# A change to a kernel

A Trainium2 kernel in Tile. Each change is traced through the code before it is run; then its result is given, and at the end why.

## The inputs

From the reference program:

~~~python
D_MODEL = 1024
BATCH = 1
SEQ = 1024
DEPTH = 2
CTX_LEN = 256
GRID_W = 64
Q_BLOCK = 128
ROPE_BASE = 10000.0
EPS = 1e-6
GQA_HEADS = 8
GQA_KV_HEADS = 2
GQA_HEAD_DIM = 64
MLA_HEADS = 8
MLA_Q_RANK = 256
MLA_KV_RANK = 128
MLA_NOPE_DIM = 64
MLA_ROPE_DIM = 32
MLA_V_DIM = 64
ATTN_WIDTH = GQA_HEADS * GQA_HEAD_DIM + MLA_HEADS * MLA_V_DIM
ATTN_SPLITS = (GQA_HEADS * GQA_HEAD_DIM, GQA_KV_HEADS * GQA_HEAD_DIM, GQA_KV_HEADS * GQA_HEAD_DIM,
               MLA_Q_RANK, MLA_KV_RANK, MLA_ROPE_DIM, ATTN_WIDTH)
ATTN_IN = (GQA_HEADS + 2 * GQA_KV_HEADS) * GQA_HEAD_DIM + MLA_Q_RANK + MLA_KV_RANK + MLA_ROPE_DIM + ATTN_WIDTH
HY_WIDTH = D_MODEL
HY_ORDER = 2
HY_SHORT = 3
HY_BANDS = 16
HY_EMB = 1 + 2 * HY_BANDS
HY_FFN = 64
HY_FAST_DECAY = 0.3
HY_SLOW_DECAY = 1.5
HY_DECAY_TARGET = 1e-2
kernel_name = "hybrid_gqa_mla_hyena_prefix_dit"
~~~

The reference program's inputs, by name, type and shape:

~~~text
x: float32 [1, 1024, 1024]
c: float32 [1, 1024]
ctx: float32 [1, 256, 1024]
c_ctx: float32 [1024]
ada_w: float32 [2, 1024, 3072]
ada_b: float32 [2, 3072]
norm_w: float32 [2, 1024]
attn_w_in: float32 [1, 1024, 2208]
attn_q_norm: float32 [1, 64]
attn_k_norm: float32 [1, 64]
mla_q_norm: float32 [1, 256]
mla_kv_norm: float32 [1, 128]
mla_w_uq: float32 [1, 256, 768]
mla_w_ukv: float32 [1, 128, 1024]
attn_w_out: float32 [1, 1024, 1024]
hy_w_in: float32 [1, 1024, 4096]
hy_conv_w: float32 [1, 3, 3072]
hy_conv_b: float32 [1, 3072]
hy_ffn_w1: float32 [1, 33, 64]
hy_ffn_b1: float32 [1, 64]
hy_ffn_w2: float32 [1, 64, 64]
hy_ffn_b2: float32 [1, 64]
hy_ffn_w3: float32 [1, 64, 4096]
hy_ffn_b3: float32 [1, 4096]
hy_freq: float32 [1, 64]
hy_skip: float32 [1, 2, 1024]
hy_w_out: float32 [1, 1024, 1024]
final_norm_w: float32 [1024]
~~~

## The kernel

This version passes the check below. Parts that the changes do not touch are left out, as marked.

~~~python
from contextlib import ExitStack
import numpy as np
import concourse.bass as bass
import concourse.tile as tile
from concourse import mybir
F32 = mybir.dt.float32
F32R = mybir.dt.float32r
AF = mybir.ActivationFunctionType
ALU = mybir.AluOpType
AX = mybir.AxisListType
PSUM = bass.MemoryType.PSUM
DRAM = bass.MemoryType.DRAM
P = 128
D = 1024
T = 1024
NT = 8
NC = 2
NK = 8
KEYS = 1280
EPS = 1e-6
SC_A = 64.0 ** -0.5
SC_M = 96.0 ** -0.5
PI_IN = 3.1415925
C1 = 6.28125
# ... lines 25 to 30 stand in the diff
    def __init__(self):
        self.now = 0.0
        self.live = []
        self.n = 0
    def add(self, prio, gen, delay=0.0):
        self.live.append([prio, self.n, gen, self.now + delay, None])
        self.n += 1
    def step(self, s):
        try:
            r = next(s[2])
        except StopIteration:
            self.live.remove(s)
            return
        if callable(r):
            s[4] = r
            s[3] = self.now
        else:
            self.now += r[0]
            s[3] = self.now + r[1]
    def run(self):
        while self.live:
            for s in self.live:
                if s[4] is not None and s[4]():
                    s[4] = None
                    s[3] = max(s[3], self.now)
            ok = [s for s in self.live if s[4] is None]
            if not ok:
                raise RuntimeError("streams wait for each other")
            go = [s for s in ok if s[3] <= self.now]
            if go:
                self.step(min(go, key=lambda s: s[:2]))
            else:
                self.now = min(s[3] for s in ok)
def mm3(nc, ps, lh, ll, rh, rl, start, stop):
    nc.tensor.matmul(ps, lh, rh, start=start, stop=False)
    nc.tensor.matmul(ps, lh, rl, start=False, stop=False)
    nc.tensor.matmul(ps, ll, rh, start=False, stop=stop)
def f(ap):
    return ap.bitcast(F32)
def backbone(tc, I, out, dbg=None):
    nc = tc.nc
    es = ExitStack()
    def pool(name, side="left", **k):
        return tc.tile_pool(name=name, bufs=1, side=side, reuse_waits="tile", **k)
    def dump(name, ap):
        if dbg is not None and name in dbg:
            nc.sync.dma_start(dbg[name], ap)
    psum = es.enter_context(tc.tile_pool(name="psum", bufs=1, space=PSUM))
    dram = es.enter_context(tc.tile_pool(name="dram", bufs=1, space=DRAM))
    cp = es.enter_context(pool("const"))
    cnt = [0]
    def nm(s):
        cnt[0] += 1
        return f"{s}_{cnt[0]}"
    def pw():
        return psum.tile([P, 1024], F32, tag="w", bufs=2, name=nm("pw"))
    psel = [0, "ttcv"]
    def pq():
        psel[0] = (psel[0] + 1) % len(psel[1])
        t = psel[1][psel[0]]
        return psum.tile([P, 512], F32, tag=t, bufs=2 if t == "t" else 1, name=nm("pq"))
    x1d = dram.tile([NT, P, D], F32, tag="x1d", name="x1d")
    Kd = dram.tile([2, NT, P, 2048], F32, tag="Kd", name="Kd")
    zd = dram.tile([NT, P, T], F32, tag="zd", name="zd")
    gbd = dram.tile([2, D], F32, tag="gbd", name="gbd")
    ident = cp.tile([P, P], F32, tag="ident", name="ident")
    ones = cp.tile([P, P], F32, tag="ones", name="ones")
    nc.vector.memset(ones, 1.0)
    eps = cp.tile([P, 1], F32, tag="eps", name="eps")
    nc.vector.memset(eps, EPS)
    def colvec(pl, src, n, name):
        t = pl.tile([P, n], F32, tag=name, name=name)
        nc.scalar.dma_start(t, src.rearrange("(k p) -> p k", p=P))
        return t
    def rstd_of(pl, ssq, n, d, name):
        s = pl.tile([P, n], F32, tag="rs_s", bufs=3, name=nm(name))
        nc.scalar.activation(s, ssq, AF.Sqrt, bias=eps, scale=1.0 / d)
        r = pl.tile([P, n], F32, tag="rs_r", bufs=4, name=nm(name))
        nc.vector.reciprocal(r, s)
# ... lines 110 to 113 left out
    def ada_layer(pl, layer, who, bufs):
        w = I["ada_w"][layer].rearrange("(p k) n -> p k n", k=NK)
        bT = pl.tile([P, 2, NK], F32, tag="adab", bufs=1, name=nm("adab"))
        for i in range(2):
            nc.sync.dma_start(bT[:, i], I["ada_b"][layer, i * D:(i + 1) * D].rearrange("(k p) -> p k", p=P))
        ps = psum.tile([P, 512], F32, tag="c", bufs=1, name=nm("pada"))
        wts = []
        def load():
            j = len(wts)
            if j < 2 * NK:
                wts.append(pl.tile([P, D], F32, tag="xt", bufs=bufs, name=nm("adaw")))
                nc.sync.dma_start(wts[j], w[:, j // 2, j % 2 * D:(j % 2 + 1) * D])
        for j in range(bufs - 1):
            load()
        yield 0, 2.5
        for j in range(2 * NK):
            load()
# ... lines 131 to 135 left out
        row = pl.tile([P, D], F32, tag="xt", bufs=bufs, name=nm("adar"))[:, :512]
        nc.vector.tensor_copy(row, ps)
        yield 0, 0.8
        ps = psum.tile([P, 512], F32, tag="c", bufs=1, name=nm("pada"))
        for j in range(4):
            nc.tensor.transpose(ps[:, j * P:(j + 1) * P], row[:, j * P:(j + 1) * P], ident)
        pv = ps.rearrange("p (j i r) -> p i j r", i=4, r=32)
        yield 0.43, 0.3
        for r, n_ in enumerate(who):
# ... lines 145 to 151 left out
            ada[n_, layer, "shift"], ada[n_, layer, "scale"] = sh, sc
        done.add(("ada", layer))
    def ada_gate(pl, layer, bufs):
        w = I["ada_w"][layer].rearrange("(p k) n -> p k n", k=NK)
        ps = psum.tile([P, 512], F32, tag="c", bufs=1, name=nm("pada"))
        wts = []
        def load():
            k = len(wts)
            if k < NK:
                wts.append(pl.tile([P, D], F32, tag="xt", bufs=bufs, name=nm("adaw")))
                nc.sync.dma_start(wts[k], w[:, k, 2 * D:3 * D])
        for k in range(bufs - 1):
            load()
        yield 0, 2.5
        for k in range(NK):
            load()
# ... lines 168 to 171 left out
        gb = pl.tile([P, D], F32, tag="xt", bufs=bufs, name=nm("adag"))[:, :512]
# ... lines 173 to 179 left out
    def modulate_T(pl, xr, hi, lo, t0, A, S):
        n = len(xr)
        W = n * P
        for k in range(NK):
            ps = pq()
            for i, t in enumerate(xr):
                nc.tensor.transpose(ps[:, i * P:(i + 1) * P], t[:, k * P:(k + 1) * P], ident)
            hv = hi[:, k, t0:t0 + W]
            nc.scalar.activation(hv, ps[:, :W], AF.Identity, bias=S[:, k:k + 1], scale=A[:, k:k + 1])
            raw = pl.tile([P, W], F32, tag="mraw", bufs=2, name=nm("mraw"))
            nc.vector.tensor_scalar(raw, ps[:, :W], A[:, k:k + 1], S[:, k:k + 1], ALU.mult, ALU.add)
            nc.gpsimd.tensor_tensor(lo[:, k, t0:t0 + W], raw, f(hv), ALU.subtract)
    def sum_sq(pl, xt, bufs=3):
        ssq = pl.tile([P, 1], F32, tag="ssq", bufs=4, name=nm("ssq"))
        xr = pl.tile([P, D], F32, tag="xr", bufs=bufs, name=nm("xr"))
        nc.scalar.activation(xr, xt, AF.Square, accum_out=ssq)
        return xr, rstd_of(pl, ssq, 1, D, "rx")
    def normalise(pl, xt, bufs=3):
        xr, r = sum_sq(pl, xt, bufs)
        nc.gpsimd.tensor_scalar(xr, xt, r, 0.0, ALU.mult, ALU.add)
# ... lines 200 to 202 left out
    h0h = hp.tile([P, NK, T], F32R, tag="h0h", name="h0h")
    h0l = hp.tile([P, NK, T], F32R, tag="h0l", name="h0l")
    phx = ExitStack()
    hxp = phx.enter_context(pool("hx", "right"))
    hxh = hxp.tile([P, NK, 256], F32R, tag="hxh", name="hxh")
    hxl = hxp.tile([P, NK, 256], F32R, tag="hxl", name="hxl")
# ... lines 209 to 218 left out
    FKc = fp.tile([P, P], F32, tag="FK", name="FKc")
    FBk = fp.tile([P, 16, P], F32, tag="FBk", name="FBk")
    tng = fp.tile([P, 16], F32, tag="tng", name="tng")
    CB = 256
    b4s = [fp.tile([34, CB], F32R, tag=f"b4{i}", name=f"b4{i}") for i in range(2)]
    coef = {}
    def coefs(p):
        if p >= NT:
# ... lines 227 to 229 left out
        w3r = fp.tile([P, CB], F32, tag="w3r", bufs=1, name=nm("w3r"))
        for h in range(2):
            nc.sync.dma_start(w3r[64 * h:64 * h + 64, :].rearrange("k (o c) -> k o c", o=2), w3v[h][:, :, c])
        b3r = fp.tile([2, CB], F32, tag="b3r", bufs=1, name=nm("b3r"))
        nc.sync.dma_start(b3r.rearrange("d (o c) -> d o c", o=2), I["hy_ffn_b3"][0].rearrange("(o d c) -> d o c", o=2, d=2)[:, :, c])
        dl = fp.tile([P, P], F32, tag="dlt", bufs=2, name=nm("dlt"))
        nc.sync.dma_start(dl, I["absd"][c].partition_broadcast(P))
        coef[p] = [w3r, b3r, dl]
    def split_coefs(p):
        w3r, b3r, dl = coef[p]
        w3h = fp.tile([P, CB], F32R, tag="w3h", bufs=2, name=nm("w3h"))
        w3l = fp.tile([P, CB], F32R, tag="w3l", bufs=2, name=nm("w3l"))
        nc.scalar.copy(w3h, w3r)
# ... lines 243 to 246 left out
        nc.scalar.copy(b4[0:2], b3r)
        nc.vector.tensor_tensor(b4[32:34], b3r, f(b4[0:2]), ALU.subtract)
        coef[p] = w3h, w3l, b4, dl
    def mlp():
# ... lines 251 to 273 left out
        nc.sync.dma_start(FKc, I["FK"])
        nc.sync.dma_start(ident, I["ident"])
# ... lines 276 to 293 left out
        for q in (1, 0):
            ps = pq()
# ... lines 296 to 303 left out
        nc.scalar.copy(ind, indr)
# ... lines 305 to 307 left out
        for q in (1, 0):
            ps = pq()
# ... lines 310 to 313 left out
        nc.sync.dma_start(FBk, I["FBk"])
        for q in (1, 0):
# ... lines 316 to 318 left out
            nc.scalar.copy(Hh[:, c], Hr[:, c])
# ... lines 320 to 322 left out
        fw_box.append(fw_es.enter_context(pool("filtw", "right")))
# ... lines 324 to 327 left out
    def gen(fw):
        steps = [(p, gq) for p in range(NT) for gq in range(3, -1, -1)]
        decs = {}
        def decay(i):
            if i < len(steps):
                p, gq = steps[i]
                decs[i] = fw.tile([P, 4, P], F32, tag="dec", bufs=2, name=nm("dec"))
                for j in range(4):
                    nc.scalar.activation(decs[i][:, j], coef[p][-1], AF.Exp,
                                         scale=tng[:, 4 * gq + j:4 * gq + j + 1])
        coefs(1)
        decay(0)
        for n, (p, gq) in enumerate(steps):
            if gq == 3:
# ... lines 342 to 344 left out
                aT = fw.tile([P, 16, CB], F32, tag="aT", bufs=2, name=nm("aT"))
                acc = fw.tile([P, 1024], F32, tag="kacc", bufs=1, name=nm("kacc"))
            ps = pw()
            for i in range(4):
                g = 4 * gq + i
                pv = ps[:, i * CB:(i + 1) * CB]
# ... lines 351 to 353 left out
            kn = fw.tile([P, 1024], F32, tag="kern", bufs=3, name=nm("kern"))
            nc.vector.tensor_tensor(kn.rearrange("p (g o c) -> p g o c", g=4, o=2), ps.rearrange("p (g o c) -> p g o c", g=4, o=2),
                                    decs.pop(n).unsqueeze(2).to_broadcast([P, 4, 2, P]), ALU.mult)
            decay(n + 1)
            if gq == 3:
                nc.scalar.activation(acc, kn, AF.Abs)
            else:
                ab = fw.tile([P, 1024], F32, tag="kabs", bufs=1, name=nm("kabs"))
                nc.scalar.activation(ab, kn, AF.Abs)
                nc.gpsimd.tensor_tensor(acc, acc, ab, ALU.add)
            if gq == 0:
                nc.gpsimd.tensor_tensor(acc[:, :512], acc[:, :512], acc[:, 512:], ALU.add)
                sums = fw.tile([P, CB], F32, tag="ksum", bufs=1, name=nm("ksum"))
                nc.gpsimd.tensor_tensor(sums, acc[:, :CB], acc[:, CB:2 * CB], ALU.add)
                S.add(6, tail(fw, p, aT, sums, kn), 2.0)
                coefs(p + 2)
                coef.pop(p)
            else:
                S.add(2, first_stage(aT, kn, 4 * gq), 6.0)
            if gq == 2 and p + 1 < NT:
                split_coefs(p + 1)
    def first_stage(aT, kn, g0):
# ... lines 376 to 383 stand in the diff
        def load(uc):
            au = fw.tile([P, 4, CB], F32, tag="au", bufs=2, name=nm("au"))
            for i in range(4):
                u = 4 * uc + i
                nc.sync.dma_start(au[:, i, :], aT[8 * u:8 * u + 8, :, :])
            aus[uc] = au
        yield lambda: p == 0 or ("B", p - 1) in done
        load(0)
        load(1)
        yield 0, 4.0
        pn = pq()
        nc.tensor.matmul(pn[:, :CB], ones, sums, start=True, stop=True)
        rn = fw.tile([P, CB], F32, tag="rn", bufs=2, name=nm("rn"))
        nc.vector.reciprocal(rn, pn[:, :CB])
        yield 0.43, 1.0
        for uc in range(4):
            au = aus.pop(uc)
            for j in range(2):
# ... lines 402 to 414 stand in the diff
    xsrcs = (("x", I["ctx"].rearrange("b (g m) d -> g m (b d)", m=P), NC),
             ("l", I["x"].rearrange("b (m g) d -> g m (b d)", g=NT), NT))
    def row_stats(ap):
        ssq = fp.tile([P, NC + NT], F32, tag="ssq", name="ssq")
        srcs = [src[t] for _, src, nt in xsrcs for t in range(nt)]
        xs = []
        def load():
            xt = ap.tile([P, D], F32, tag="xt", bufs=4, name=nm("xs"))
            nc.sync.dma_start(xt, srcs[len(xs)])
            xs.append(xt)
        for t in range(3):
            load()
        yield 0, 2.5
        for t in range(NC + NT):
            if len(xs) < NC + NT:
                load()
            nc.scalar.activation(xs[t], xs[t], AF.Square, accum_out=ssq[:, t:t + 1])
            yield 0, 1.5
        rr = fp.tile([P, NC + NT], F32, tag="rr", name="rr")
        nc.scalar.activation(rr, ssq, AF.Sqrt, bias=eps, scale=1.0 / D)
        nc.vector.reciprocal(rr, rr)
# ... lines 436 to 464 stand in the diff
            yield from ada_layer(ap, 0, ("l", "x"), 4)
            yield from row_stats(ap)
        with pool("xprep") as xp:
            yield from xprep(xp)
            yield from ada_layer(xp, 1, ("l",), 4)
            for i in range(2):
                yield from ada_gate(xp, i, 4)
    def filters():
        yield lambda: "mlp" in done
        yield from gen(fw_box[0])
    psel[1] = "ttv"
    S.add(-1, mlp(), 0)
    S.add(5, filters(), 0)
    S.add(7, tokens(), 0)
    with tc.manual_schedule(engines=ENG):
        S.run()
    psel[1] = "ttcv"
    fw_es.close()
    fp_es.close()
    if dbg is not None and "Kd" in dbg:
        nc.sync.dma_start(dbg["Kd"], Kd)
    ck_es = ExitStack()
    ckp = ck_es.enter_context(pool("ck"))
    ckh = ckp.tile([P, KEYS], F32R, tag="ckh", name="ckh")
    ckl = ckp.tile([P, KEYS], F32R, tag="ckl", name="ckl")
    kpe = ckp.tile([P, KEYS], F32R, tag="kpe", name="kpe")
    gt_es = ExitStack()
    gtp = gt_es.enter_context(pool("gate"))
    gT = gtp.tile([P, NK, T], F32, tag="gT", name="gT")
    pp_es = ExitStack()
    pp = pp_es.enter_context(pool("pout"))
    NKT = NC + NT
    pA = pp.tile([P, NKT, 288], F32, tag="pA", name="pA")
    pB = pp.tile([P, NKT, 128], F32, tag="pB", name="pB")
    pC = pp.tile([P, NT, 256], F32, tag="pC", name="pC")
    pD = pp.tile([P, NT, 512], F32, tag="pD", name="pD")
# ... lines 501 to 506 left out
    def evac(dst, src):
        flip[0] ^= 1
        if flip[0]:
            nc.scalar.copy(dst, src)
        else:
            nc.vector.tensor_copy(dst, src)
    def banks4():
        flip[0] ^= 1
        if flip[0]:
            return [pq() for _ in range(4)]
# ... lines 517 to 519 left out
    def load_half(ci, hf):
        w, cols, _ = chunks[ci]
# ... lines 522 to 525 left out
        W = 320
        wh = wp.tile([P, 4, W], F32R, tag="wh", bufs=3, name=nm("wh"))
        wl = wp.tile([P, 4, W], F32R, tag="wl", bufs=3, name=nm("wl"))
        for k in range(4):
# ... lines 530 to 532 left out
            nc.scalar.copy(wh[:, k, :w], r[:, :w])
            nc.gpsimd.tensor_tensor(wl[:, k, :w], r[:, :w], f(wh[:, k, :w]), ALU.subtract)
        halves[ci, hf] = (wh, wl)
    def in_chunks():
        load_half(0, 0)
        load_half(0, 1)
        for ci in range(4):
            w, _, outs = chunks[ci]
            tiles = ([("x", t) for t in range(NC)] if ci < 2 else []) + [("l", t) for t in range(NT)]
# ... lines 542 to 544 left out
            for gi, g in enumerate(groups):
                bk = banks4()
                for hf in range(2):
# ... lines 548 to 550 left out
                    for (who, t), ps in zip(g, bk):
                        hh, hl = (hxh, hxl) if who == "x" else (h0h, h0l)
# ... lines 553 to 556 left out
                        if hf == 1:
                            for dst, c0, at, n in outs:
                                if dst is pC and who == "x":
                                    continue
                                tt = t + NC if dst in (pA, pB) and who == "l" else t
# ... lines 562 to 567 left out
        yield from gates()
    def gates():
        with pool("wg") as wp:
            wt = {}
            def load(i):
                if i < 8:
                    r = wp.tile([P, NK, P], F32, tag="wr", bufs=2, name=nm("wr"))
                    nc.sync.dma_start(r, win[:, :, 1184 + i * P:1184 + (i + 1) * P])
                    wh = wp.tile([P, NK, P], F32R, tag="wh", bufs=2, name=nm("wh"))
                    wl = wp.tile([P, NK, P], F32R, tag="wl", bufs=2, name=nm("wl"))
                    nc.scalar.copy(wh, r)
                    nc.gpsimd.tensor_tensor(wl, r, f(wh), ALU.subtract)
                    wt[i] = wh, wl
            load(0)
            for i in range(8):
                load(i + 1)
                wh, wl = wt.pop(i)
                ps = pw()
                for hf in range(2):
                    c = slice(hf * 512, (hf + 1) * 512)
                    for k in range(NK):
                        mm3(nc, ps[:, c], wh[:, k], wl[:, k], h0h[:, k, c], h0l[:, k, c], k == 0, k == NK - 1)
# ... lines 590 to 595 left out
    def rope(rp, dst, x, n, h, C_, S_, hq):
        w = 4 * hq
        t1 = rp.tile([P, 1280], F32, tag="rt1", bufs=1, name=nm("rt1"))[:, :n * h * w].rearrange("p (t h e) -> p t h e", h=h, e=w)
        t2 = rp.tile([P, 1024], F32, tag="rt2", bufs=1, name=nm("rt2"))[:, :n * h * w].rearrange("p (t h e) -> p t h e", h=h, e=w)
        for hf in range(2):
            b_ = 2 * hq * hf
            for a_ in range(2):
                o_ = slice(b_ + a_ * hq, b_ + (a_ + 1) * hq)
                i_ = slice(b_ + (1 - a_) * hq, b_ + (2 - a_) * hq)
                nc.gpsimd.tensor_tensor(t2[:, :, :, o_], x[:, :, :, i_], S_[:, :, o_].unsqueeze(2).to_broadcast([P, n, h, hq]), ALU.mult)
        nc.vector.tensor_tensor(t1, x, C_.unsqueeze(2).to_broadcast([P, n, h, w]), ALU.mult)
        nc.vector.tensor_tensor(dst, t1, t2, ALU.add)
# ... lines 608 to 611 left out
    def elementwise():
        yield lambda: ("chunk", 1) in done
        rp = rp_es.enter_context(pool("rope", "right"))
        cs = rp.tile([P, 2, NT, 64], F32, tag="cs", name="cs")
        nc.sync.dma_start(cs[:, 0], I["cosA"])
        nc.sync.dma_start(cs[:, 1], I["sinA"])
        csK = rp.tile([P, 2, NT, 32], F32, tag="csK", name="csK")
# ... lines 619 to 629 left out
        tbk = rp.tile([P, 2, NT, 64], F32, tag="tbk", name="tbk")
        for a_ in range(2):
            nc.gpsimd.tensor_tensor(tbk[:, a_], cs[:, a_], wvs["k"][:, a_:a_ + 1].to_broadcast([P, NT, 64]), ALU.mult)
        for a_ in range(2):
            nc.gpsimd.tensor_tensor(cs[:, a_], cs[:, a_], wvs["q"][:, a_:a_ + 1].to_broadcast([P, NT, 64]), ALU.mult)
# ... lines 635 to 647 left out
        nc.scalar.activation(rk[:, 0:20], ss[:, 0:20], AF.Sqrt, bias=eps, scale=1.0 / 64)
        nc.scalar.activation(rk[:, 20:30], ss[:, 20:30], AF.Sqrt, bias=eps, scale=1.0 / 128)
        nc.vector.reciprocal(rk, rk)
        x4 = xk.rearrange("p t (h e) -> p t h e", e=64)
        r4 = rk[:, 0:20].rearrange("p (t h) -> p t h", h=2)
        nc.vector.tensor_tensor(x4, x4, r4.unsqueeze(3).to_broadcast([P, NKT, 2, 64]), ALU.mult)
        yield 0, 2.0
        nc.vector.tensor_tensor(pB, pB, rk[:, 20:30].unsqueeze(2).to_broadcast([P, NKT, 128]), ALU.mult)
        done.add("ckv")
        yield 0, 1.5
        nc.vector.tensor_tensor(x4[:, 0:2], x4[:, 0:2], wvs["k"][:, 0].unsqueeze(1).unsqueeze(1).to_broadcast([P, 2, 2, 64]), ALU.mult)
        rope(rp, x4[:, 2:], x4[:, 2:], NT, 2, tbk[:, 0], tbk[:, 1], 16)
        yield 0, 5.0
        xp_ = pA[:, 2:, 256:288].unsqueeze(2)
        rope(rp, xp_, xp_, NT, 1, csK[:, 0], csK[:, 1], 8)
# ... lines 663 to 677 left out
        nc.scalar.activation(r2[:, 0:64], ss2[:, 0:64], AF.Sqrt, bias=eps, scale=1.0 / 64)
        nc.scalar.activation(r2[:, 64:72], ss2[:, 64:72], AF.Sqrt, bias=eps, scale=1.0 / 256)
        nc.vector.reciprocal(r2, r2)
        yield 0, 0.5
        for tg in range(4):
            x4 = pD[:, 2 * tg:2 * tg + 2].rearrange("p t (h e) -> p t h e", e=64)
            r4 = r2[:, 16 * tg:16 * tg + 16].rearrange("p (t h) -> p t h", h=8)
            nc.vector.tensor_tensor(x4, x4, r4.unsqueeze(3).to_broadcast([P, 2, 8, 64]), ALU.mult)
# ... lines 686 to 688 left out
        for tg in range(2):
            nc.vector.tensor_tensor(pC[:, 4 * tg:4 * tg + 4], pC[:, 4 * tg:4 * tg + 4],
                                    r2[:, 64 + 4 * tg:68 + 4 * tg].unsqueeze(2).to_broadcast([P, 4, 256]), ALU.mult)
# ... lines 692 to 694 left out
    def latents():
        yield lambda: "ckv" in done and ("chunk", 3) in done
        yield 0, 2.0
        for t0, t1 in KB3:
            c = slice(t0 * P, t1 * P)
            W = (t1 - t0) * P
            ps = pq()
            for i in range(t0, t1):
                nc.tensor.transpose(ps[:, (i - t0) * P:(i - t0 + 1) * P], pB[:, i], ident)
            nc.scalar.copy(ckh[:, c], ps[:, :W])
# ... lines 705 to 708 left out
        for t0, t1 in KB3:
            c = slice(t0 * P, t1 * P)
            W = (t1 - t0) * P
            ps = pq()
            for i in range(t0, t1):
                nc.tensor.transpose(ps[0:32, (i - t0) * P:(i - t0 + 1) * P], pA[:, i, 256:288], ident)
            nc.scalar.copy(kpe[0:32, c], ps[0:32, :W])
# ... lines 716 to 740 left out
    Qa = [qtile("Qa") for _ in range(8)]
    QA, QB = {}, {}
    def stacks():
# ... lines 744 to 746 left out
        for t0, t1 in KB3:
            c = slice(t0 * P, t1 * P)
            W = (t1 - t0) * P
            ps = pq()
            for i in range(t0, t1):
                nc.tensor.transpose(ps[:, (i - t0) * P:(i - t0 + 1) * P], pA[:, i, 0:128], ident)
            for v in range(2):
                b_ = slice(64 * v, 64 * v + 64)
                nc.scalar.copy(K1[v][0:64, c], ps[b_, :W])
                nc.scalar.copy(K1[v][64:128, c], ps[b_, :W])
                nc.vector.tensor_tensor(K2[v][0:64, c], ps[b_, :W], f(K1[v][b_, c]), ALU.subtract)
            yield 0.43, 0
        for pr in range(4):
            for tg in range(2):
                c = slice(tg * 512, tg * 512 + 512)
                ps = pq()
                for i in range(4):
                    nc.tensor.transpose(ps[:, i * P:(i + 1) * P], pD[:, 4 * tg + i, pr * P:(pr + 1) * P], ident)
                stack_q(nc, ps, Qa[2 * pr], Qa[2 * pr + 1], c)
                yield 0.43, 0
        for tg in range(2):
            c = slice(tg * 512, tg * 512 + 512)
            for k in range(2):
                ps = pq()
                for i in range(4):
                    nc.tensor.transpose(ps[:, i * P:(i + 1) * P], pC[:, 4 * tg + i, k * P:(k + 1) * P], ident)
                nc.scalar.copy(cqh[:, k, c], ps)
                nc.vector.tensor_tensor(cql[:, k, c], ps, f(cqh[:, k, c]), ALU.subtract)
                yield 0.43, 0
    S.add(0, stacks(), 0)
    with tc.manual_schedule(engines=ENG):
        S.run()
    pp_es.close()
    pv2 = psum.tile([P, 512], F32, tag="v", bufs=1, name="pv2")
    s3 = [0]
    def p3():
        s3[0] = (s3[0] + 1) % 3
        return psum.tile([P, 512], F32, tag="ttc"[s3[0]], bufs=(2, 2, 1)[s3[0]], name=nm("p3"))
    ap_es = ExitStack()
    ap_ = ap_es.enter_context(pool("att"))
    Q2 = [ap_.tile([P, 512], F32R, tag=f"Q2{i}", name=f"Q2{i}") for i in range(2)]
    dneg = ap_.tile([4, 4], F32, tag="dneg", name="dneg")
    mq_es = ExitStack()
    mq = mq_es.enter_context(pool("mq", "right"))
    vm_es = ExitStack()
    box = {}
    def attention():
        for i in range(2):
            nc.gpsimd.memset(f(Q2[i][64:128]), 0.0)
        nc.gpsimd.tensor_scalar(dneg, ident[0:4, 0:4], -1.0, 0.0, ALU.mult, ALU.add)
        groups = [(k, h, q) for k in range(2) for h in range(8) for q in range(2)]
        def keys_of(kind, h):
            if kind == 0:
                v = h // 4
                return K1[v], Qa[h], lambda gi, cs: [(K1[v], Qa[h][:, cs]), (K2[v], Q2[gi % 2])]
            ka, kb, kc = box["K", h]
            return ka, QA[h], lambda gi, cs: [(kb, QB[h][:, cs]), (ka, QA[h][:, cs]), (kc, QA[h][:, cs])]
        mxs = {}
        def max_piece(gi, p):
            kind, h, q = groups[gi]
            K, Q, _ = keys_of(kind, h)
# ... lines 808 to 811 left out
            ps = p3()
# ... lines 813 to 819 left out
        def max_rows(gi):
# ... lines 821 to 823 left out
            ps = p3()
            nc.tensor.transpose(ps[0:4, 0:P], m4, ident)
            if kind == 0:
                b_ = 64 * (h % 2)
                nc.scalar.copy(Q2[gi % 2][0:64], f(Qa[h][b_:b_ + 64, cs]))
# ... lines 829 to 831 left out
            nc.vector.tensor_tensor(dst.rearrange("p (a q) -> p a q", q=P), ps[0:4, 0:P].unsqueeze(1).to_broadcast([4, 4, P]),
                                    dneg.unsqueeze(2).to_broadcast([4, 4, P]), ALU.mult)
# ... lines 834 to 854 left out
        def sums(gi):
            ps, a = pvs.pop(gi), accs.pop(gi)
            pr = p3()
            for i in range(4):
                nc.tensor.matmul(pr[32 * i:32 * i + 32, 0:P], ones[:, 0:32], a[:, i * P:(i + 1) * P], start=True, stop=True)
            Rs[gi] = ap_.tile([P, P], F32, tag="R", bufs=1, name=nm("R"))
            nc.vector.reciprocal(Rs[gi], pr[:, 0:P])
# ... lines 862 to 883 left out
        for gi, (kind, h, q) in enumerate(groups):
# ... lines 885 to 890 left out
            for s in range(5):
# ... lines 892 to 895 left out
                cost = 0
# ... lines 897 to 901 left out
                for j in range(2):
                    kt = 2 * s + j
                    for i, (l, r) in enumerate(passes):
                        nc.tensor.matmul(ps[:, 512 * j:512 * j + 512], l[:, kt * P:(kt + 1) * P], r,
                                         start=i == 0, stop=i == len(passes) - 1)
                        cost += 0.213
                    if j == 0 and nxt:
                        cost += max_piece(gi + 1, nxt[0])
# ... lines 910 to 912 left out
                nc.scalar.activation(PT, ps.rearrange("p (a q) -> p a q", q=512), AF.Exp, scale=SC_A if kind == 0 else SC_M)
                if nxt:
                    cost += max_piece(gi + 1, nxt[1])
                if later:
                    add(*later[-1])
                later.append((gi, s, PT, prev))
                prev = PT
                for j in range(2):
                    if old is not None:
                        pv(*old[:3], j)
                        cost += 0.46
                    if j == 0 and nxt:
                        cost += max_piece(gi + 1, nxt[2])
                if s == 4 and gi + 1 < 32:
                    max_rows(gi + 1)
                    cost += 0.1
                if s == 0 and gi > 1:
                    scale_out(gi - 2)
                if s == 2 and gi > 0:
                    sums(gi - 1)
                    cost += 0.3
                if s == 3 and gi > 0:
                    spread(gi - 1)
                    cost += 0.1
                yield cost, 0.02
# ... lines 938 to 944 left out
        sums(31)
# ... lines 946 to 950 left out
    def key_stack(h):
        ka, kb, kc = box["K", h]
        src = I["w_ukv"]
        wp = box["uk"]
        r = wp.tile([P, 64], F32, tag="ukr", bufs=1, name=nm("ukr"))
        nc.sync.dma_start(r, src[:, 64 * h:64 * h + 64])
# ... lines 957 to 960 left out
        nc.scalar.copy(wh, r)
        nc.vector.tensor_tensor(wl, r, f(wh), ALU.subtract)
        yield 0, 2.0
        for c0, w in ((0, 512), (512, 512), (1024, 256)):
            ps = p3()
            c = slice(c0, c0 + w)
            mm3(nc, ps[0:64, :w], wh, wl, ckh[:, c], ckl[:, c], True, True)
            nc.scalar.copy(ka[0:64, c], ps[0:64, :w])
            nc.vector.tensor_tensor(kc[0:64, c], ps[0:64, :w], f(ka[0:64, c]), ALU.subtract)
            nc.scalar.copy(kb[0:64, c], f(ka[0:64, c]))
            yield 3 * w / 2400, 0.5
        done.add(("K", h))
    def mla_prep():
# ... lines 974 to 983 left out
        def uq_split(r):
# ... lines 985 to 988 left out
            nc.scalar.copy(wh, r)
            nc.gpsimd.tensor_tensor(wl, r, f(wh), ALU.subtract)
            return wh, wl
        def mm_uq(wh, wl, hf):
            ps = p3()
# ... lines 994 to 1001 left out
        def nope(pr):
# ... lines 1003 to 1006 left out
            for hf in range(2):
                ps = mm_uq(wh, wl, hf)
                c = slice(hf * 512, hf * 512 + 512)
                for i in range(2):
                    b_ = slice(64 * i, 64 * i + 64)
                    A, B = QA[2 * pr + i], QB[2 * pr + i]
                    nc.scalar.copy(A[0:64, c], ps[b_])
                    nc.vector.tensor_tensor(B[0:64, c], ps[b_], f(A[0:64, c]), ALU.subtract)
                yield 1.28, 1.0
        def pe(j):
# ... lines 1017 to 1019 left out
            for r in rs:
                ws.append(uq_split(r))
                yield 0, 3.0
            for hf in range(2):
                c = slice(hf * 512, hf * 512 + 512)
                t = []
                for i, tb in enumerate(("cosM", "sinM")):
# ... lines 1027 to 1029 left out
                    t.append(ct)
# ... lines 1031 to 1036 left out
                nc.scalar.copy(ph_, t[0])
                nc.gpsimd.tensor_tensor(pl2, t[0], f(ph_), ALU.subtract)
                box["pe", j, hf] = ph_, pl2
        def pe_out(j, hs):
            for hf in range(2):
                c = slice(hf * 512, hf * 512 + 512)
                ph_, pl2 = box["pe", j, hf]
                for h in hs:
                    s_ = slice(32 * h, 32 * h + 32)
                    A, B = QA[4 * j + h], QB[4 * j + h]
                    nc.sync.dma_start(f(A[64:96, c]), f(ph_[s_]))
# ... lines 1048 to 1051 left out
        yield from pe(0)
        yield 0, 2.0
        pe_out(0, range(4))
        for pr in range(2):
            yield from nope(pr)
# ... lines 1057 to 1062 left out
        nc.scalar.copy(K1[0][64:96], f(kpe[0:32]))
        nc.scalar.copy(K2[0][64:96], f(kpe[0:32]))
        nc.scalar.copy(K2[0][96:128], f(kpe[32:64]))
# ... lines 1066 to 1068 left out
        yield from key_stack(0)
        yield from pe(1)
        yield 0, 2.0
        pe_out(1, range(2))
        yield from nope(2)
# ... lines 1074 to 1077 left out
        yield from nope(3)
# ... lines 1079 to 1089 left out
        nc.scalar.copy(uvh, r)
# ... lines 1091 to 1093 left out
        for kt in range(NKT):
            c = slice(kt * P, (kt + 1) * P)
            ps = p3()
# ... lines 1097 to 1104 left out
        nc.scalar.copy(K1[1][64:128], f(K1[0][64:128]))
        nc.scalar.copy(K2[1][64:128], f(K2[0][64:128]))
        nc.gpsimd.memset(f(kc1[64:128]), 0.0)
        yield from key_stack(1)
        for h in range(2, 8):
            yield lambda: ("end", 1, h - 2, 1) in done
            yield from key_stack(h)
    wo = []
    def out_weights():
        yield lambda: "Vm" in done
        wp = box["vp"]
        for k in range(NK):
            yield lambda: ("end", 1, k, 1) in done
            r = wp.tile([P, D], F32, tag="wor", bufs=1, name=nm("wor"))
            nc.sync.dma_start(r, I["attn_w_out"][0][k * P:(k + 1) * P, :])
            yield 0, 4.0
            wh, wl = qtile("woh"), qtile("wol")
            nc.scalar.copy(wh, r)
            yield 0, 1.0
            nc.gpsimd.tensor_tensor(wl, r, f(wh), ALU.subtract)
            wo.append((wh, wl))
    S.add(5, attention(), 0)
    S.add(3, mla_prep(), 0)
    S.add(4, out_weights(), 0)
    with tc.manual_schedule(engines=ENG):
        S.run()
    dump("og", gT)
    vm_es.close()
    kv_es.close()
    ap_es.close()
    h1_es = ExitStack()
    h1p = h1_es.enter_context(pool("h1", "right"))
    h1h = h1p.tile([P, NK, T], F32R, tag="h1h", name="h1h")
    h1l = h1p.tile([P, NK, T], F32R, tag="h1l", name="h1l")
    with pool("outp") as op:
        gb0 = ckp.tile([P, KEYS], F32, tag="kpe", bufs=1, name="gb0")[:, :D]
        nc.sync.dma_start(gb0, gbd[0].partition_broadcast(P))
        xsrc = I["x"].rearrange("b (m g) d -> g m (b d)", g=NT)
        spl, xrs = {}, {}
        def split_o(t):
            if t < NT:
                oh = op.tile([P, NK, P], F32R, tag="oh", bufs=2, name=nm("oh"))
                ol = op.tile([P, NK, P], F32R, tag="ol", bufs=2, name=nm("ol"))
                nc.scalar.copy(oh, gT[:, :, t * P:(t + 1) * P])
                nc.gpsimd.tensor_tensor(ol, gT[:, :, t * P:(t + 1) * P], f(oh), ALU.subtract)
                spl[t] = oh, ol
        def tail(t, ps):
            xt = ckp.tile([P, KEYS], F32, tag="ckh", bufs=1, name=nm("xt"))[:, :D]
            x1 = ckp.tile([P, KEYS], F32, tag="ckl", bufs=1, name=nm("x1"))[:, :D]
            nc.sync.dma_start(xt, xsrc[t])
            nc.vector.tensor_tensor(x1, ps, gb0, ALU.mult)
            nc.gpsimd.tensor_tensor(x1, x1, xt, ALU.add)
# ... lines 1157 to 1164 left out
            t0 = (t - 1) * P
            A, Sh = ada["l", 1, "scale"], ada["l", 1, "shift"]
            for k in range(NK):
                ps = pq()
                for i in range(2):
                    nc.tensor.transpose(ps[:, i * P:(i + 1) * P], xr[i][:, k * P:(k + 1) * P], ident)
                hv = h1h[:, k, t0:t0 + 256]
                nc.scalar.activation(hv, ps[:, :256], AF.Identity, bias=Sh[:, k:k + 1], scale=A[:, k:k + 1])
                raw = op.tile([P, 256], F32, tag="mraw", bufs=2, name=nm("mraw"))
                nc.vector.tensor_scalar(raw, ps[:, :256], A[:, k:k + 1], Sh[:, k:k + 1], ALU.mult, ALU.add)
                nc.gpsimd.tensor_tensor(h1l[:, k, t0:t0 + 256], raw, f(hv), ALU.subtract)
                yield 0.22, 0
            done.add(("tr", t // 2))
        def out_proj():
            split_o(0)
            for t in range(NT):
# ... lines 1181 to 1214 left out
    W_ = [[qtile(n_) for _ in range(2)] for n_ in ("wr", "wh", "wl")]
    U_ = [f(qtile("u")) for _ in range(2)]
    Z_ = [qrow("z") for _ in range(2)]
    U1_ = [qrow("u1") for _ in range(2)]
    U2_ = [f(qtile("u2")) for _ in range(3)]
    sg = f(qtile("sg"))
    z1 = yp.tile([P, NT, P], F32, tag="z1", name="z1")
    y2 = yp.tile([P, NT, P], F32, tag="y2", name="y2")
    k3 = lambda ap: ap.rearrange("p (k c) -> p k c", c=P)
    jobs = [(b, j) for b in range(NT) for j in range(4)]
    free = {"aT": 1, "mid": 1, "bT": 1, "ib": 1}
# ... lines 1226 to 1230 left out
    def w_split(j):
        if j < len(jobs):
            r, wh, wl = (w[j % 2] for w in W_)
            nc.scalar.copy(wh, f(r))
# ... lines 1235 to 1259 left out
    def finish(b, kind, ps):
# ... lines 1261 to 1267 left out
        nc.scalar.activation(u, ps, AF.Identity, bias=cw[:, 3, ct:ct + 1], scale=cw[:, 1, ct:ct + 1])
# ... lines 1269 to 1278 left out
        for q in range(2):
            ps = pq()
            for i in range(4):
                g = 4 * q + i
                nc.tensor.transpose(ps[:, i * P:(i + 1) * P], u[:, g * P:(g + 1) * P], ident)
            nc.scalar.copy(z[:, 4 * q:4 * q + 4, :], ps.rearrange("p (g c) -> p g c", c=P))
            yield 0.43, 0.8
        done.add((("z1", "z2")[kind], b))
    def conv(z, o, b):
        yield take("aT")
        free["aT"] -= 1
        aT = yp.tile([P, 16, P], F32, tag="caT", bufs=1, name=nm("caT"))
        for q in range(2):
            for p in range(2):
                ps = pq()
                nc.tensor.matmul(ps, FA[:, p], z[:, 4 * q:4 * q + 4, :].rearrange("p g c -> p (g c)"), start=True, stop=True)
                nc.scalar.copy(aT[:, 8 * p + 4 * q:8 * p + 4 * q + 4, :], ps.rearrange("p (g c) -> p g c", c=P))
# ... lines 1296 to 1299 left out
        Kv = Kd[o, b].rearrange("(k p) (u c) -> p k u c", k=2, c=P)
# ... lines 1301 to 1303 left out
        def load(uc):
            us = slice(4 * uc, 4 * uc + 4)
            au = yp.tile([P, 4, P], F32, tag="cau", bufs=2, name=nm("cau"))
            for i in range(4):
                u = 4 * uc + i
                nc.sync.dma_start(au[:, i, :], aT[8 * u:8 * u + 8, :, :])
            K = yp.tile([P, 2, 4, P], F32, tag="K", bufs=2, name=nm("K"))
            for h in range(2):
                nc.sync.dma_start(K[64 * h:64 * h + 64], Kv[:, :, us, :])
            if uc == 0:
                nc.sync.dma_start(K[64:65, 0, 0, :], Kd[o, b, 64:65, 0:P])
                nc.gpsimd.memset(K[0:1, 1, 0, :], 0.0)
                nc.gpsimd.memset(K[64:65, 1, 0, :], 0.0)
            nc.gpsimd.tensor_tensor(K[:, 0], K[:, 0], skp.unsqueeze(1).to_broadcast([P, 4, P]), ALU.add)
            aus[uc], Ks[uc] = au, K
        def spectrum(uc):
            au, K = aus.pop(uc), Ks.pop(uc)
            ps = pq()
            for i in range(4):
                nc.tensor.matmul(ps[:, i * P:(i + 1) * P], FB[:, 4 * uc + i, :], au[:, i, :], start=True, stop=True)
# ... lines 1324 to 1330 left out
            A1s[uc] = A1
        load(0)
        load(1)
        yield 0, 6.0
        for uc in range(5):
            if uc < 4:
                spectrum(uc)
                if uc < 2:
                    load(uc + 2)
                if uc == 1:
                    free["aT"] += 1
                yield 0.86, 2.2
            if uc == 0:
# ... lines 1344 to 1347 left out
            us = slice(4 * uc - 4, 4 * uc)
            A1 = A1s.pop(uc - 1)
            ps = pq()
            for i in range(4):
                nc.tensor.matmul(ps[:, i * P:(i + 1) * P], GB[:, 4 * uc - 4 + i, :], A1[:, i, :], start=True, stop=True)
            nc.scalar.copy(bT[:, us, :], ps.rearrange("p (u c) -> p u c", c=P))
# ... lines 1354 to 1358 left out
        for q in range(2):
# ... lines 1360 to 1364 left out
            ibs.append(ib)
# ... lines 1366 to 1369 left out
        for q in range(2):
            ps = pq()
# ... lines 1372 to 1377 left out
            else:
                nc.scalar.copy(y2[:, t, :], pv)
            yield 1.72, 3.5
        free["ib"] += 1
    def chain(b):
        yield lambda: ("z1", b) in done and (b == 0 or ("z", b - 1) in done)
        yield from conv(Z_[b % 2], 0, b)
        done.add(("u1", b))
        yield from conv(z1, 1, b)
        yield lambda: ("u2g", b) in done
        u2g = U2_[b % 3]
        for q in range(2):
            ps = pq()
            for i in range(4):
                nc.tensor.transpose(ps[:, i * P:(i + 1) * P], y2[:, 4 * q + i, :], ident)
# ... lines 1393 to 1398 left out
    for b in range(NT):
# ... lines 1400 to 1406 left out
    with pool("fin") as op:
        wo = []
        for k in range(NK):
            r = op.tile([P, D], F32, tag="wor", bufs=2, name=nm("wor"))
            nc.sync.dma_start(r, I["hy_w_out"][0][k * P:(k + 1) * P, :])
            wh, wl = qtile("woh"), qtile("wol")
            nc.scalar.copy(wh, r)
            nc.gpsimd.tensor_tensor(wl, r, f(wh), ALU.subtract)
            wo.append((wh, wl))
        gb1 = op.tile([P, D], F32, tag="gb", name="gb1")
        nc.sync.dma_start(gb1, gbd[1].partition_broadcast(P))
        fw = op.tile([P, D], F32, tag="fw", name="fw")
        nc.sync.dma_start(fw, I["final_norm_w"].partition_broadcast(P))
        zT = zd.rearrange("k p t -> p k t")
        osrc = out.rearrange("b (m g) d -> g m (b d)", g=NT)
        for t in range(NT):
# ... lines 1423 to 1426 left out
            nc.scalar.copy(zh, zr)
            nc.gpsimd.tensor_tensor(zl, zr, f(zh), ALU.subtract)
            xt = op.tile([P, D], F32, tag="xt", bufs=2, name=nm("xt"))
            nc.sync.dma_start(xt, x1d[t])
# ... lines 1431 to 1435 left out
            x2 = op.tile([P, D], F32, tag="x2", bufs=2, name=nm("x2"))
            nc.vector.tensor_tensor(x2, ps, gb1, ALU.mult)
            nc.gpsimd.tensor_tensor(x2, x2, xt, ALU.add)
            r = sum_sq(op, x2)[1]
            nc.vector.scalar_tensor_tensor(x2, x2, r, fw, ALU.mult, ALU.mult)
# ... lines 1441 to 1443 left out
def stack_q(nc, ps, A, B, c):
    nc.scalar.copy(A[0:64, c], ps[0:64])
    nc.scalar.copy(B[64:128, c], ps[64:128])
    nc.vector.tensor_tensor(A[64:128, c], ps[0:64], f(A[0:64, c]), ALU.subtract)
    nc.vector.tensor_tensor(B[0:64, c], ps[64:128], f(B[64:128, c]), ALU.subtract)
def constants():
    W = lambda num, den: np.exp(-2j * np.pi * (np.asarray(num) % den) / den)
# ... lines 1451 to 1464 left out
    FK = np.zeros((P, P))
# ... lines 1466 to 1470 left out
    t1 = np.arange(64)
    B = np.zeros((16, 64, 2, 2, 64))
    G = np.zeros((16, 2, 64, 64, 2))
    for u in range(1, 16):
        for k1 in range(64):
            w = W(t1 * (u + 32 * k1), 2048)
# ... lines 1477 to 1481 left out
    for k1 in range(32):
        w = W(t1 * 32 * k1, 2048)
# ... lines 1484 to 1486 left out
        w = W(t1 * (16 + 32 * k1), 2048)
        B[0, :, 1, 0, 32 + k1], B[0, :, 1, 1, 32 + k1] = w.real, w.imag
        G[0, 0, 32 + k1, :, 1], G[0, 1, 32 + k1, :, 1] = 2 * w.real, 2 * w.imag
    B[0, :, 0, 1, 0] = W(t1 * 1024, 2048).real
    G[0, 1, 0, :, 0] = W(t1 * 1024, 2048).real
    FB = np.zeros((P, 16, P))
    FBk = np.zeros((P, 16, P))
    GB = np.zeros((P, 16, P))
    for p in range(2):
        for t in range(64):
# ... lines 1497 to 1500 left out
            FBk[(p * 4 + j) * 16 + g] = B[:, t, p].reshape(16, P)
    IA = np.zeros((P, 2, P))
    t2 = np.arange(16)
    for u in range(16):
        if u == 0:
            a = np.stack([np.ones(16), W(t2 * 16, 32).real])
# ... lines 1507 to 1522 left out
    lo, hi = np.log(1e-2) / 1.5, np.log(1e-2) / 0.3
    absd = np.abs(np.linspace(lo, hi, 1024))
# ... lines 1525 to 1540 left out
    r = dict(FA=FA, FK=FK, FB=FB, FBk=FBk, GB=GB, IA=IA, emb=emb2, tneg=tneg, absd=absd, ind=ind,
# ... lines 1542 to 1544 left out
             ident=np.eye(P))
# ... lines 1546 to 1559 left out
def kernel(**inputs):
    import concourse.bacc as bacc
    from concourse.bass_utils import run_bass_kernel_spmd
# ... lines 1563 to 1572 left out
~~~

## The check

Each version is built for the chip and then run in the instruction-level simulator with its race detector on. The run must end, and the outputs must be finite and agree with the reference within bounds. A version can fail by a data race, a semaphore race, a deadlock, NaN or inf, wrong values, a read of memory that it has not written, or a refusal by the build. The simulator fills memory that was never written with NaN and refuses most reads of bytes that still belong to an earlier tile. Tile gives a tile its slot at its first write; tiles of one tag take their slots in the order in which the code first writes them, while other ready work may be reordered; a deadlock over slots is found when the kernel is built.

## Change 1, to the kernel above

~~~diff
--- before.py
+++ after.py
@@ -25,6 +25,7 @@
 C2 = 0.0019350051879882812
 C3 = 3.0198372195022047e-07
 MAGIC = 12582912.0
+EV = 0.1
 class Ctx:
     pass
 class Streams:
@@ -376,8 +377,8 @@
         for j in range(2):
             pa = pq()
             nc.tensor.matmul(pa, FKc, kn[:, j * 512:(j + 1) * 512], start=True, stop=True)
+            yield 0.86, EV
             nc.scalar.copy(aT[:, g0 + 2 * j:g0 + 2 * j + 2, :], pa.rearrange("p (g c) -> p g c", c=CB))
-            yield 0.86, 0
     def tail(fw, p, aT, sums, kn):
         yield from first_stage(aT, kn, 0)
         aus = {}
@@ -402,13 +403,13 @@
                 pb = pq()
                 for i in range(2):
                     nc.tensor.matmul(pb[:, i * CB:(i + 1) * CB], FBk[:, 4 * uc + 2 * j + i, :], au[:, 2 * j + i, :], start=True, stop=True)
+                yield 0.85, EV
                 kc = fw.tile([P, 2, 2, P], F32, tag="kc", bufs=2, name=nm("kc"))
                 nc.vector.tensor_tensor(kc.rearrange("p h u c -> p u h c"), pb.rearrange("p (u h c) -> p u h c", h=2, c=P),
                                         rn.rearrange("p (h c) -> p h c", c=P).unsqueeze(1).to_broadcast([P, 2, 2, P]), ALU.mult)
                 u0 = 4 * uc + 2 * j
                 nc.sync.dma_start(Kd[:, p, :, u0 * P:(u0 + 2) * P].rearrange("h p f -> p h f"),
                                   kc.rearrange("p h u c -> p h (u c)"))
-                yield 0.85, 0.5
             if uc < 2:
                 load(uc + 2)
         done.add(("B", p))
@@ -436,29 +437,38 @@
         rst.extend(rr[:, t:t + 1] for t in range(NC + NT))
     rst = []
     def xprep(xp):
-        for (who, src, nt), hi, lo in zip(xsrcs, (hxh, h0h), (hxl, h0l)):
+        srcs = [src[t] for _, src, nt in xsrcs for t in range(nt)]
+        xts = []
+        def load():
+            if len(xts) < NC + NT:
+                xt = xp.tile([P, D], F32, tag="xt", bufs=4, name=nm("xt"))
+                nc.sync.dma_start(xt, srcs[len(xts)])
+                xts.append(xt)
+        load()
+        load()
+        yield 0, 3.0
+        for (who, _, nt), hi, lo in zip(xsrcs, (hxh, h0h), (hxl, h0l)):
             A, Sh = ada[who, 0, "scale"], ada[who, 0, "shift"]
             for t in range(0, nt, 2):
-                xs = []
-                for i in range(2):
-                    xt = xp.tile([P, D], F32, tag="xt", bufs=4, name=nm("xt"))
-                    nc.sync.dma_start(xt, src[t + i])
-                    xs.append(xt)
-                yield 0, 3.0
+                t_ = t + (NC if who == "l" else 0)
+                xs = xts[t_:t_ + 2]
+                load()
+                load()
                 for i, xt in enumerate(xs):
-                    nc.vector.tensor_scalar(xt, xt, rst[t + i + (NC if who == "l" else 0)], 0.0, ALU.mult, ALU.add)
+                    nc.vector.tensor_scalar(xt, xt, rst[t_ + i], 0.0, ALU.mult, ALU.add)
                     yield 0, 1.0
                 t0 = t * P
                 for k in range(NK):
                     ps = pq()
                     for i in range(2):
                         nc.tensor.transpose(ps[:, i * P:(i + 1) * P], xs[i][:, k * P:(k + 1) * P], ident)
+                    yield 0.22, EV
                     hv = hi[:, k, t0:t0 + 256]
                     nc.scalar.activation(hv, ps[:, :256], AF.Identity, bias=Sh[:, k:k + 1], scale=A[:, k:k + 1])
                     raw = xp.tile([P, 256], F32, tag="mraw", bufs=2, name=nm("mraw"))
                     nc.vector.tensor_scalar(raw, ps[:, :256], A[:, k:k + 1], Sh[:, k:k + 1], ALU.mult, ALU.add)
+                    yield 0, 0.5
                     nc.gpsimd.tensor_tensor(lo[:, k, t0:t0 + 256], raw, f(hv), ALU.subtract)
-                    yield 0.22, 0.5
     def tokens():
         with pool("ada0") as ap:
             yield lambda: "x0" in done
~~~

### Trace

Step 1. The diff in its order.
- `EV = 0.1` is a new module constant, used only as a delay in yields.
- `first_stage`: the yield moves between the matmul into `pa = pq()` and the `nc.scalar.copy` into `aT`. It touches PSUM tags "t" and "v".
- `tail`: the yield moves between the matmuls into `pb` and the DVE multiply into `kc`, with the DMA to `Kd` after it. It touches the same PSUM tags and SBUF tag "kc".
- `xprep` loads: `srcs`, `xts` and `load()` fetch ahead on tag "xt", bufs 4.
- `xprep` body: a yield stands between the transposes into `ps = pq()` and the ACT activation and DVE `tensor_scalar`. Another stands before the gpsimd subtract on "mraw".

Step 2. Indices of the prefetch. `srcs` has 2 + 8 = 10 entries, context first. Two loads come before the loop. In trip 0 (`who` "x", t = 0) t_ is 0, `xts[0:2]` is taken, and loads 2 and 3 follow. For "l" at t = 0, t_ is 2, `xts[2:4]` is taken, and loads 4 and 5 follow. A middle trip, t = 4, has t_ = 6 and loads 8 and 9. The last, t = 6, has t_ = 8, takes `xts[8:10]`, and `load()` is stopped by `len(xts) < NC + NT`. The old index `t + i + NC` equals `t_ + i`. Values agree.

Step 3. Slots of "xt". After trip 0's loads four tiles are live in four slots. Trip 1 loads tiles 4 and 5 into the slots of 0 and 1, whose last readers are trip 0's transposes, already issued. The following `ada_layer(xp, 1, ("l",), 4)` takes the same tag after the last transposes. No cycle forms here.

Step 4. "mraw" and "kc". Only one `xprep` runs, and each raw is read by gpsimd before the second next raw is written. `kc` is created, written and sent to DRAM without a yield between. `hv` is written by ACT in the same step as raw and read afterwards. These close.

Step 5. Does the later copy into `aT` slip behind the loads that read it? `first_stage` for gq = 1 is added with delay 6.0 at priority 2. The tail is added one filter step later with delay 2.0 at priority 6, and now spends at least 1.72 + 0.2 in its own first stage before `load(0)`. Both paths grew by the same two waits of 0.1, and the priority 2 stream wins whenever both are ready. The relative margin is not visibly smaller. The exact filter step cost lies in lines left out (351 to 353).

Step 6. PSUM slots under the new yields. `psel[1] = "ttv"` applies throughout this run. Tag "t" has two banks and "v" has one, so every third `pq()` is a "v". Formerly each `pq()` was written and evacuated inside one step of one stream, so in trace order no bank was left open. Now a stream yields with an unread bank. Which streams can hold one together? `first_stage` (priority 2), `tail` (priority 6), possibly two tails at once because a tail's own first stage comes before its wait on `("B", p - 1)`, and `xprep` through `tokens` (priority 7).

Step 7. How long can the lowest priority holder be kept away? `step` sets `self.now += r[0]` and makes the stream ready at now + r[1]. `run` picks `min(go, key=lambda s: s[:2])`, the lowest priority number among the ready. EV is 0.1, while a first stage step costs 0.86 and a tail step 0.85. If two higher streams are live, each becomes ready again while the other's step advances the clock. They alternate, and `xprep` waits although its time has come.

Step 8. By hand, at a moment when `xprep` holds the single "v" bank, tile n:
- `xprep` yields 0.22, 0.1. The tail is ready, and `tokens` has the larger number.
- Tail: evacuates its earlier bank, then matmuls into n+1 ("t"); the clock moves 0.85. A `first_stage` becomes ready meanwhile.
- `first_stage`: j = 0, matmul into n+2 ("t"); 0.86 passes.
- The tail is ready, as 0.1 is below 0.86. It evacuates n+1 and matmuls into n+3, which is "v", the bank that n still owns.
- `first_stage` is ready: its ACT copy of n+2, then j = 1 into n+4.
- The tail is ready: its DVE multiply reads n+3.
- Only afterwards may `xprep` emit the activation and the `tensor_scalar` that read n.

Step 9. Is that order fatal? Under `tc.manual_schedule(engines=ENG)` the streams' order is taken as the engines' order; the contents of `ENG` are left out. The matmul into n+3 needs the release of n, which needs the DVE `tensor_scalar` on n. That stands in the DVE queue behind the multiply of n+3, which needs the matmul into n+3. The Trainium skill states under PSUM that the ScalarE and VectorE queues are strict FIFO, and under TensorE that MATMULs start and complete in program order. So the cycle closes: PE on DVE, DVE on PE.

Step 10. Can the free "t" slot rescue it? A "t" tile may take whichever "t" bank is free, so a held "t" leaves one other. A held "v" leaves none. The two cases differ, and the "v" case comes up in one of three `pq()` calls.

Step 11. Does the overlap happen? `xprep` makes 5 pairs times 8 values of k, 40 `pq()` calls. Each tail makes 8 `pb` steps separated by 0.1, and a `first_stage` of two steps arrives from each of three of four gq steps. Filters at priority 5 also run ahead of tail and `xprep`, which lengthens a hold further. If `tokens` reaches `xprep` while filters run, many meetings are possible. When it reaches it depends on costs partly in left-out lines, so certainty is not available. A tail holding "v" can be passed by filters and two first stages in the same way.

Step 12. Could a wait in the code prevent it? None of the new yields is a condition on banks; all are plain time pairs, and `run` raises only on callable waits. `pq()` counts calls and knows nothing of open tiles. Nothing printed bounds open tiles to the three banks in rotation order.

Step 13. Weighing. The prefetch, "mraw", "kc" and operand rules close. The open item is the held PSUM bank over a priority scheduler, with a full cycle traced in steps 8 and 9. It would be found at build as a deadlock over slots. No race is expected, since Tile orders accesses to a reused bank. The forecast is a deadlock, with room for a pass if the real timing keeps `xprep` and the tails from being starved while they hold "v".

Verdict before the run: it deadlocks (chance of passing: 35 in 100).

### Result

The version deadlocked.

~~~text
DeadlockException: Deadlock detected!
Tile xt_306_1412 (needed by I-1413, InstDMACopy from kernel.py::445) is waiting for a slot of tag 'xt' of pool 'xprep' (bufs=4); all of that tag's slots are held by xt_180_906, xt_181_908, xt_196_961, xt_197_963.
Tile au_227_1104 (needed by I-1105, InstDMACopy from kernel.py::389) is waiting for a slot of tag 'au' of pool 'filtw' (bufs=2); all of that tag's slots are held by au_198_967, au_199_972.
Tile pq_219_1065 (needed by I-1066, InstMatmult from kernel.py::405) is waiting for a slot of tag 'v' of pool 'psum' (bufs=1); all of that tag's slots are held by pq_209_1021.
Tile w3r_300_1392 (needed by I-1393, InstDMACopy from kernel.py::233) is waiting for a slot of tag 'w3r' of pool 'filt' (bufs=1); all of that tag's slots are held by w3r_234_1128.
Tile b3r_301_1395 (needed by I-1396, InstDMACopy from kernel.py::235) is waiting for a slot of tag 'b3r' of pool 'filt' (bufs=1); all of that tag's slots are held by b3r_235_1131.
Tile dlt_302_1397 (needed by I-1398, InstDMACopy from kernel.py::237) is waiting for a slot of tag 'dlt' of pool 'filt' (bufs=2); all of that tag's slots are held by dlt_176_885, dlt_236_1133.
If the tiles on a line above must be live at the same time, raise bufs= for their tag or give some of them another tag.
  line 1579, in kernel: with tile.TileContext(nc) as tc:
~~~

## Trying a fix

Step 8 found it: line 405 is the tail's matmul, and `pq_219` wants tag 'v' while `pq_209` stays unread, its reader likely starved `xprep`. The `xt`, `au` and coefficient lines follow. Due evacuations must run first; step 5's unproved `aT` order, which that disturbs, needs an explicit wait.

~~~diff
--- before.py
+++ after.py
@@ -35,5 +35,5 @@
         self.n = 0
     def add(self, prio, gen, delay=0.0):
-        self.live.append([prio, self.n, gen, self.now + delay, None])
+        self.live.append([prio, self.n, gen, self.now + delay, None, False])
         self.n += 1
     def step(self, s):
@@ -43,4 +43,5 @@
             self.live.remove(s)
             return
+        s[5] = not callable(r) and len(r) > 2
         if callable(r):
             s[4] = r
@@ -60,5 +61,5 @@
             go = [s for s in ok if s[3] <= self.now]
             if go:
-                self.step(min(go, key=lambda s: s[:2]))
+                self.step(min(go, key=lambda s: (not s[5], s[0], s[1])))
             else:
                 self.now = min(s[3] for s in ok)
@@ -371,15 +372,16 @@
                 coef.pop(p)
             else:
-                S.add(2, first_stage(aT, kn, 4 * gq), 6.0)
+                S.add(2, first_stage(p, aT, kn, 4 * gq), 6.0)
             if gq == 2 and p + 1 < NT:
                 split_coefs(p + 1)
-    def first_stage(aT, kn, g0):
+    def first_stage(p, aT, kn, g0):
         for j in range(2):
             pa = pq()
             nc.tensor.matmul(pa, FKc, kn[:, j * 512:(j + 1) * 512], start=True, stop=True)
-            yield 0.86, EV
+            yield 0.86, EV, True
             nc.scalar.copy(aT[:, g0 + 2 * j:g0 + 2 * j + 2, :], pa.rearrange("p (g c) -> p g c", c=CB))
+        done.add(("A", p, g0))
     def tail(fw, p, aT, sums, kn):
-        yield from first_stage(aT, kn, 0)
+        yield from first_stage(p, aT, kn, 0)
         aus = {}
         def load(uc):
@@ -389,5 +391,5 @@
                 nc.sync.dma_start(au[:, i, :], aT[8 * u:8 * u + 8, :, :])
             aus[uc] = au
-        yield lambda: p == 0 or ("B", p - 1) in done
+        yield lambda: (p == 0 or ("B", p - 1) in done) and all(("A", p, g) in done for g in (0, 4, 8, 12))
         load(0)
         load(1)
@@ -404,5 +406,5 @@
                 for i in range(2):
                     nc.tensor.matmul(pb[:, i * CB:(i + 1) * CB], FBk[:, 4 * uc + 2 * j + i, :], au[:, 2 * j + i, :], start=True, stop=True)
-                yield 0.85, EV
+                yield 0.85, EV, True
                 kc = fw.tile([P, 2, 2, P], F32, tag="kc", bufs=2, name=nm("kc"))
                 nc.vector.tensor_tensor(kc.rearrange("p h u c -> p u h c"), pb.rearrange("p (u h c) -> p u h c", h=2, c=P),
@@ -463,5 +465,5 @@
                     for i in range(2):
                         nc.tensor.transpose(ps[:, i * P:(i + 1) * P], xs[i][:, k * P:(k + 1) * P], ident)
-                    yield 0.22, EV
+                    yield 0.22, EV, True
                     hv = hi[:, k, t0:t0 + 256]
                     nc.scalar.activation(hv, ps[:, :256], AF.Identity, bias=Sh[:, k:k + 1], scale=A[:, k:k + 1])
~~~

Every printed step that leaves a bank open costs at least 0.22, more than EV, so the oldest open bank is due and read before a third opens. Thus at most two consecutive `pq()` tiles are open, and 'v', which returns after three calls, is free. The `("A", p, g)` wait keeps all `aT` copies before the loads. The order of other streams shifts, and left-out filter timing could still expose a cycle on "kern" or another tag. Chance of passing: 77 in 100.

The patched version passed the check.

The run confirms that the build finds an order and the simulated values agree; the patched version was not run on a chip. It cures the fault and keeps the yields, giving up strict priority for due reads. "must run first" and "needs an explicit wait" overstate: a wait for a free bank could also do, and the `("A", p, g)` wait was not tested alone. The protection rests on costs above `EV`; `mlp` is left out.

## Why change 1 failed

`pq()` picks a tag by rotation and ignores tiles still open, so in a manual schedule a tag can come round while all its slots are held by tiles whose reads have not been emitted. The new write then waits for those reads. If they are emitted behind work in the ACT or DVE queue that needs the new write, the build finds a cycle. Tag "v" has one slot, so one open tile is enough there. Tag "t" has two slots, so one open tile is not enough. Before the change, the three streams emitted matmul and evacuation in one step, with no yield between, and that kept the printed lines safe. The holder stays likely `xprep`, since the message does not name its stream.

On a chip. The build stops while the instructions are being ordered, so no program exists and nothing reaches a chip.

The trace in hindsight. The forecast was right. Steps 6 to 9 decided it: an open 'v' bank, priority scheduling and a second 'v' matmul emitted before the first tile's reads. Recounted, n+3 is again 'v' under "ttv", and `xprep` makes 5 × 8 = 40 calls. Step 11's doubt whether streams meet over a held 'v' is settled by the message, with `pb` as the waiter. Step 5's "Both paths grew by the same two waits of 0.1" is false. Other streams aside, the last copy of `first_stage` formerly came 0.86 after its start and now comes 1.72 + 0.2 after it, because the yields moved ahead of the copies. The tail's path to `load(0)` grew only by 0.2, from 1.72 to 1.92, so the margin shrank by 0.86. Whether it was enough rested on left-out filter costs. The deadlock message does not turn on this, and the patch makes the order explicit. Step 9 rested on the unseen `ENG`, and step 11 on left-out timing. Step 3's prefetch order is not contradicted: the `xt` wait is likely downstream, and the patched version passed with the prefetch untouched. Step 12 holds as well: a plain time pair gave no bound, and the patched version added priority for due reads to supply one.

To carry over. When a yield is put between a PSUM tile's write and its read in a priority scheduled stream, check whether other streams can ask for the same tag while all its slots are held and before that read is emitted, and whether the read then stands behind work that needs the new tile. A rotation that ignores open tiles does not prevent it.
